# A change to a kernel

A Trainium2 kernel in raw Bass. Each change is traced through the code before it is run; then its result is given, and at the end why.

## The inputs

From the reference program:

~~~python
D_MODEL = 1024
BATCH = 1
SEQ = 256
DEPTH = 2
HEAD_DIM = 64
Q_BLOCK = 128
ROPE_THETA = 10000.0
NORM_EPS = 1e-6
A_HEADS = 8
A_KV_HEADS = 2
IDX_HEADS = 4
IDX_DIM = 64
DSA_TOPK = 256
B_HEADS = 8
B_KV_HEADS = 2
SWA_WINDOW = 128
C_HEADS = 8
C_KV_HEADS = 2
CMP_STRIDE = 16
CMP_LEN = 2 * CMP_STRIDE
CMP_HIDDEN = 128
SLC_BLOCK = 64
SLC_TOPN = 16
NSA_WINDOW = 512
D_HEADS = 8
Q_LORA = 256
KV_LORA = 128
NOPE_DIM = 64
ROPE_DIM = 32
V_DIM = 64
N_EVEN = (DEPTH + 1) // 2
N_ODD = DEPTH // 2
AB_SPLITS = (A_HEADS * HEAD_DIM, A_KV_HEADS * HEAD_DIM, A_KV_HEADS * HEAD_DIM, IDX_HEADS * IDX_DIM, IDX_DIM, IDX_HEADS, A_HEADS * HEAD_DIM, B_HEADS * HEAD_DIM, B_KV_HEADS * HEAD_DIM, B_KV_HEADS * HEAD_DIM, B_HEADS * HEAD_DIM)
AB_COLS = sum(AB_SPLITS)
AB_WIDTH = (A_HEADS + B_HEADS) * HEAD_DIM
CD_SPLITS = (C_HEADS * HEAD_DIM,) + (C_KV_HEADS * HEAD_DIM,) * 6 + (C_HEADS * 3, C_HEADS * HEAD_DIM, Q_LORA, KV_LORA, ROPE_DIM, D_HEADS * V_DIM)
DEPTH_2 = 1
N_MOD = 6
def setup_inputs(seed=0):
    out = dict(first_inputs(seed))
    for name, value in second_inputs(seed + 1).items():
        if name != "x":
            out[name + "_2"] = value
    return out
def setup_inputs(seed=0):
    import zlib
    import numpy as np
    out = dict(_drawn_inputs(seed))
    spreads = {}
    factors = {'a_qk_norm': 8.0,
     'a_kidx_norm': 3.982,
     'b_qk_norm': 8.0,
     'b_sinks': 64.0,
     'cd_norm': 4.69,
     'c_q_norm': 8.0,
     'c_k_norm': 8.0,
     'c_cmp_pe': 4.367,
     'd_q_lat_norm': 8.0,
     'd_kv_lat_norm': 7.853,
     'd_nope_norm': 8.0,
     'd_rope_norm': 8.0,
     'norm1_g_2': 40.739,
     'lambda_q1_2': 8.0,
     'lambda_k1_2': 8.0,
     'lambda_q2_2': 3.318,
     'lambda_k2_2': 8.0,
     'subln_g_2': 200.0,
     'pool_scale_2': 4.389,
     'norm2_g_2': 24.718,
     'b_router_group_2': 44.443,
     'b_router_expert_2': 48.363,
     'final_g_2': 25.505}
    for name, (base, spread) in spreads.items():
        noise = np.random.default_rng([zlib.crc32(name.encode()), seed]).standard_normal(out[name].shape)
        drawn = base * np.exp(spread * noise) if base else spread * noise
        out[name] = jnp.asarray(drawn.astype(out[name].dtype))
    for name, factor in factors.items():
        out[name] = (out[name] * factor).astype(out[name].dtype)
    return out
~~~

## The kernel

This version passes the check below. Parts that the changes do not touch are left out, as marked.

~~~python
import math
from contextlib import ExitStack
import numpy as np
import concourse.bass as bass
from concourse import mybir
P = 128
D = 1024
SEQ = 256
NT = SEQ // P
KD = D // P
HD = 64
NEG = -1.0e30
REMOVED = -3.0e38
EPS = 1e-6
TOPK_ROUNDS = min(256, SEQ // 4) // 8
N_CMP = SEQ // 16 - 1
NE = 32
FC = 4
CAP = 64
SLOTS = 6
SLOT = 4096
# ... lines 22 to 27 left out
CD_ORDER = [*((f"qc{h}", 64 * h, 64) for h in PAIRS), ("ks", 768, 128), ("kw", 1024, 128), ("kr", 2200, 32),
# ... lines 29 to 31 left out
            ("zc", 1304, 512), ("zd", 2232, 512), ("gc", 1280, 24)]
def columns(order):
    at, out = 0, {}
    for name, _, n in order:
        out[name] = at
        at += n
    return out, at
AB, AB_N = columns(AB_ORDER)
# ... lines 40 to 46 stand in the diff
               ("c_col", KD)]
def offsets(sizes):
    at, out = 0, {}
    for name, n in sizes:
        out[name] = (at, n)
        at += n
# ... lines 53 to 59 stand in the diff
ALL_UNITS = [u for part in UNITS for u in part]
U0 = [0, 8, 16, 20, 24]
def build(nc, x, ab_w, ab_out_w, cd_w, cmp_w1, cmp_w2, uq_w, ukv_w, cd_out_w, ada_w, ada_b, in_w, pool_mt, pool_w,
          router_w, out_w, norm_rows, gate_w, up_w, down_w, consts, smalls, out):
    F32, BF16, U8 = mybir.dt.float32, mybir.dt.bfloat16, mybir.dt.uint8
    ALU, ACT, AX = mybir.AluOpType, mybir.ActivationFunctionType, mybir.AxisListType
    ctx = ExitStack()
    with ctx:
        def sb(name, shape, dt=F32):
            return ctx.enter_context(nc.sbuf_tensor(name, shape, dt))
# ... lines 70 to 84 left out
        def upto(name, n):
            return sem(name), before_stage.get(name, 0) + n
        def sem(name):
            name = stage_of.get(name, name)
            if name not in made:
                made[name] = ctx.enter_context(nc.semaphore("s_" + name))
            return made[name]
        ring = [sb(f"ring{i}", [P, SLOT]) for i in range(SLOTS)]
        X = sb("X", [P, NT, D])
        hT = sb("hT", [P, KD, SEQ])
        Y = sb("Y", [P, NT, AB_N])
        MOD = sb("MOD", [P, 6, D])
        QT = sb("QT", [P, 16, SEQ])
        PB = sb("PB", [P, 2, 1024])
        PTB = sb("PTB", [P, 2, 2, 512])
# ... lines 100 to 104 left out
        dmask = sb("dmask", [P, NT, SEQ], BF16)
        st = sb("st", [P, 64])
        st2 = sb("st2", [P, 64])
        rs = sb("rs", [P, 64])
# ... lines 109 to 113 left out
        sk = sb("sk", [P, 24 * 4])
        top8 = sb("top8", [P, 8])
        tmp = sb("tmp", [P, 512])
# ... lines 117 to 123 stand in the diff
        share = sb("share", [P, P])
        RW = sb("RW", [P, KD, 36])
        cs = sb("cs", [P, 2, KD])
        WT = sb("WT", [P, NT, NE])
        bank = [ctx.enter_context(nc.psum_tensor(f"bank{i}", [P, 512], F32)) for i in range(8)]
# ... lines 129 to 132 left out
        def const(name, rows=P):
            a, n = CO[name]
            return C[0:rows, a:a + n]
        def small(name, rows=P):
            a, n = SM[name]
            return SMB[0:rows, a:a + n]
        ident = const("ident")
        scrA = PB[:, :, :].rearrange("p a n -> p (a n)")
        scrB = PTB[:, :, :, :].rearrange("p a b n -> p (a b n)")
        Dq = hT[:, :, :].rearrange("p k n -> p (k n)")[:, 0:1536].rearrange("p (t n) -> p t n", t=NT)
        mod_flat = MOD[:, :, :].rearrange("p a n -> p (a n)")
        Dk = mod_flat[:, 3584:5120].rearrange("p (t n) -> p t n", t=NT)
# ... lines 145 to 150 left out
        def part(a, n, k=1):
# ... lines 152 to 161 left out
        chunks = []
        def rows(w, k):
            return w.rearrange("(p k) n -> p k n", k=k)
        def add_cols(tag, w, total, k=KD):
            for c in range(-(-total // 512)):
                n = min(512, total - 512 * c)
                chunks.append((f"{tag}{c}", [(0, k * n, k, rows(w, k)[:, :, 512 * c:512 * c + n])],
                               (f"{tag}_mm", 2 * c + 2)))
        def add_ada(lo, hi):
            for c in range(lo, hi):
                chunks.append((f"ada{c}", [(0, SLOT, KD, rows(ada_w, KD)[:, :, 512 * c:512 * c + 512])],
                               ("ada_mm", c + 1)))
        add_cols("abin", ab_w, AB_N)
# ... lines 175 to 183 stand in the diff
        add_ada(7, 11)
        chunks.append(("pool", [(0, 2048, 8, pool_mt), (2048, 512, 4, pool_w), (2560, D, 1, norm_rows[:, 1:2])],
                       ("G_rows", 2)))
        add_ada(11, 12)
        add_cols("wout", out_w, D)
        index = {c[0]: i for i, c in enumerate(chunks)}
        NFRONT = len(chunks)
        E0 = NFRONT % SLOTS
        loads_of = [0] * SLOTS
        level = []
        for i, c in enumerate(chunks):
            loads_of[i % SLOTS] += 16 * len(c[1])
# ... lines 196 to 201 stand in the diff
        def eslot(j):
            return (E0 + j) % SLOTS
        def ada_during(u):
            return [u] if u < 7 else {U0[3]: [7], U0[3] + 1: [8], U0[3] + 2: [9], U0[3] + 3: [10, 11]}.get(u, [])
        block = ctx.enter_context(nc.Block())
        def score_of(u, h):
            kind, g, t = ALL_UNITS[u]
            K = SEQ if (t or kind == "E") else P
            b = 2 * (u % 2)
            if K == P:
# ... lines 212 to 214 left out
        def _(sp):
            sp.dma_start(X[:, :, :], x.rearrange("(t p) n -> p t n", p=P)).then_inc(sem("ld_x"), 16)
            for i, (name, parts, _) in enumerate(chunks):
# ... lines 218 to 223 left out
                for off, n, k, src in parts:
                    dst = ring[i % SLOTS][:, off:off + n].rearrange("p (k n) -> p k n", k=k)
                    sp.dma_start(dst, src).then_inc(sem(f"slot{i % SLOTS}"), 16)
# ... lines 227 to 229 left out
                if name == "win3":
                    sp.wait_ge(*upto("pv", U0[3]))
# ... lines 232 to 259 left out
            sp.dma_start(out.rearrange("(t p) n -> p t n", p=P), X[:, :, :]).then_inc(sem("st"), 16)
            sp.wait_ge(*upto("st", 16))
# ... lines 262 to 266 left out
        def _(pool):
            pool.memset(mhalf[:, :], -0.5).then_inc(sem("half"), 1)
            pool.wait_ge(*upto("half", 1))
            for n, (name, a, k) in enumerate(ROOTS):
                r = N_CMP if name == "kc" else P
                pool.wait_ge(*upto("ms", n + 1))
                pool.tensor_tensor(rs[0:r, a:a + k], st2[0:r, a:a + k], mhalf[0:r, a:a + k], ALU.pow)\
                    .then_inc(sem("root"), 1)
        @block.scalar
        def _(act):
            def sumsq(src, dst, name, scratch):
                act.activation(scratch, src, ACT.Square, accum_out=dst).then_inc(sem(name), 1)
# ... lines 279 to 303 left out
            def exp_unit(u):
                kind, g, t = ALL_UNITS[u]
                K = SEQ if (t or kind == "E") else P
# ... lines 307 to 309 left out
                scale = 96 ** -0.5 if kind == "D" else 0.125
# ... lines 311 to 314 left out
                if kind == "B":
                    act.activation(sk[:, 4 * u:4 * u + 4], sk[:, 4 * u:4 * u + 4], ACT.Exp).then_inc(sem("sinkexp"), 1)
            def evac_PT(u):
# ... lines 318 to 322 left out
                act.activation(PTB[:, u % 2, 1, :], bank[5][:, :], ACT.Copy).then_inc(sem("ptA"), 1)
            def attention(part, ada=lambda u: ()):
                lo, hi = U0[part], U0[part + 1]
                exp_unit(lo)
                exp_unit(lo + 1)
                for u in range(lo, hi):
                    evac_PT(u)
                    for c in ada(u):
                        act.wait_ge(*upto("ada_mm", c + 1))
                        act.activation(ada_p, bank[7][:, :], ACT.Copy).then_inc(sem("ada_p"), 1)
                    if u + 2 < hi:
                        exp_unit(u + 2)
# ... lines 335 to 337 left out
            act.activation(cs[:, 1, :], small("c_col"), ACT.Silu).then_inc(sem("c_e"), 1)
            evac_T("abx", KD, lambda j: hT[:, j, :], lambda j: SEQ, lambda j: SMB[:, j:j + 1])
            for c in evac_cols("abin", AB_N, 4):
                if c in (2, 4):
# ... lines 342 to 345 left out
                    act.activation(scrA[:, 0:1344], Y[:, t, 0:1344], ACT.Square).then_inc(sem("ab_sq"), 1)
            for t in range(NT):
                act.wait_ge(*upto("abin_Pa" if t == 0 else "abin_Pv", 6))
                z = Y[:, t, AB["za"]:AB["za"] + 1024]
                act.activation(z, z, ACT.Silu).then_inc(sem("ab_z"), 1)
# ... lines 351 to 355 left out
            attention(0, ada_during)
            evac_T("abm", KD, lambda j: hT[:, j, :], lambda j: SEQ)
            act.wait_ge(*upto("about_x", 4))
            norm_rows_of_x("cd")
            evac_T("cdx", KD, lambda j: hT[:, j, :], lambda j: SEQ,
                   lambda j: SMB[:, SM["cd_col"][0] + j:SM["cd_col"][0] + j + 1])
            for c in evac_cols("cdin", CD_N, 3):
                if c in (2, 4):
                    t = c // 4
                    if t == 1:
# ... lines 366 to 378 stand in the diff
                act.activation(Dk[:, 0, :].rearrange("p (h d) -> p h d", h=8)[:, 4 * half:4 * half + 4, 0:64],
                               b3[:, :, 0:64], ACT.Copy).then_inc(sem("d_a"), 1)
                act.activation(Dv[:, 0, 256 * half:256 * half + 256].rearrange("p (h d) -> p h d", h=4),
                               b3[:, :, 64:128], ACT.Copy).then_inc(sem("d_a"), 1)
            act.wait_ge(*upto("kc_raw", 1))
            act.activation(kcv[0:N_CMP, 2, :], kcv[0:N_CMP, 0, :], ACT.Square).then_inc(sem("kc_sq"), 1)
            act.wait_ge(*upto("uq_mm", 2))
            act.activation(Dq[:, 0, 0:512], bank[0][:, :], ACT.Copy).then_inc(sem("d_a"), 1)
# ... lines 387 to 404 stand in the diff
            for t in range(NT):
                act.wait_ge(*upto("c_shift", t + 1))
                if t == 1:
                    act.wait_ge(*upto("c_pv", 1))
                act.activation(scrA[:, 128 * t:128 * t + 128], scrA[:, 128 * t:128 * t + 128], ACT.Exp, scale=0.125)\
                   .then_inc(sem("c_exp"), 1)
                for half in range(2):
# ... lines 412 to 417 stand in the diff
                act.wait_ge(*upto("dq_T", j + 1))
                act.activation(QT[0:96, 2 * j:2 * j + 2, :], bank[4 + j % 4][0:96, :], ACT.Copy)\
                   .then_inc(sem("dq_Ta"), 1)
            attention(2)
            evac_T("cdm", KD, lambda j: hT[:, j, :], lambda j: SEQ)
# ... lines 423 to 426 left out
            evac_T("e1x", KD, lambda j: hT[:, j, :], lambda j: SEQ)
            for c in evac_cols("win", 2048):
                pass
            for j in range(0, 4, 2):
                act.wait_ge(*upto("eq_T", j + 1))
                act.activation(QT[:, 2 * j:2 * j + 2, :], bank[4 + j % 4][:, :], ACT.Copy).then_inc(sem("eq_Ta"), 1)
            attention(3, ada_during)
            act.wait_ge(*upto("post", U0[4]))
            for t in range(NT):
                act.activation(scrA[:, 512 * t:512 * t + 512], Y[:, t, 0:512], ACT.Square).then_inc(sem("esub_sq"), 1)
# ... lines 437 to 445 left out
            def silu_gates(e, first=False):
                for c in range(FC):
# ... lines 448 to 450 left out
                    act.activation(sig[:, c, :], bank[c][:, 0:SEQ], ACT.Silu).then_inc(sem("hid_e"), 1)
# ... lines 452 to 457 left out
            def gathered_silu(e, first=False):
# ... lines 459 to 461 left out
                act.activation(SIG, bank[1][:, 0:256], ACT.Silu).then_inc(sem("g_sig"), 1)
            def take_hidden(e, first=False):
# ... lines 464 to 466 left out
                act.activation(HG, bank[3][:, 0:256], ACT.Copy).then_inc(sem("g_hc"), 1)
# ... lines 468 to 496 left out
        def _(v):
            count = {}
            def go(ins, name):
                ins.then_inc(sem(name), 1)
                count[name] = count.get(name, 0) + 1
            def link(ins, name="dve"):
# ... lines 503 to 512 stand in the diff
                    if col is None:
                        go(v.tensor_copy(dst(j), bank[4 + j % 4][:, 0:cols(j)]), tag + "_Tv")
                    else:
                        go(v.tensor_scalar(dst(j), bank[4 + j % 4][:, 0:cols(j)], col(j), None, ALU.mult), tag + "_Tv")
# ... lines 517 to 541 left out
            def heads(ap, n, d=HD):
                return ap.rearrange("p (h d) -> p h d", h=n)
            def bc_heads(ap, n, d=HD, rws=P):
                return ap.unsqueeze(1).to_broadcast([rws, n, d])
            def bc_dim(ap, n, d=HD, rws=P):
                return ap.unsqueeze(2).to_broadcast([rws, n, d])
            def rope(z, n, cos, sin, dim, a, b, last, rws=P):
                hf = dim // 2
                go(v.tensor_tensor(a, z, bc_heads(cos, n, dim, rws), ALU.mult), "dve")
                go(v.tensor_tensor(b[:, :, 0:hf], z[:, :, hf:dim], bc_heads(sin[:, 0:hf], n, hf, rws), ALU.mult), "dve")
                link(v.tensor_tensor(b[:, :, hf:dim], z[:, :, 0:hf], bc_heads(sin[:, hf:dim], n, hf, rws), ALU.mult))
                if last:
                    go(v.tensor_tensor(z, a, b, ALU.add), last)
                else:
                    link(v.tensor_tensor(z, a, b, ALU.add))
            def tab(name, t, n):
                a, _ = CO[name]
                return C[:, a + t * n:a + t * n + n]
            def gain_heads(z, name, runs):
                at = 0
                for i, n in enumerate(runs):
                    part, g = heads(z[:, 64 * at:64 * (at + n)], n), small(name)[:, 64 * i:64 * i + 64]
# ... lines 564 to 566 left out
            def max_unit(u):
                kind, g, t = ALL_UNITS[u]
                K = SEQ if (t or kind == "E") else P
                v.wait_ge(*upto("score", u + 1))
                o = slice(4 * u, 4 * u + 4)
                scale = 96 ** -0.5 if kind == "D" else 0.125
# ... lines 573 to 585 left out
                else:
                    go(v.tensor_scalar(nmx[:, o], mx[:, o], -scale, None, ALU.mult), "nmx")
# ... lines 588 to 591 left out
                go(v.tensor_copy(PTB[:, u % 2, 0, :], bank[4][:, :]), "ptV")
            def post(u):
                kind, g, t = ALL_UNITS[u]
# ... lines 595 to 601 stand in the diff
                if kind in "SW":
                    j = 1 if kind == "S" else 2
                    gt = gates[:, t, 12 * g:12 * g + 12].rearrange("p (r j) -> p r j", j=3)[:, :, j]
# ... lines 605 to 608 left out
                if kind == "E":
                    link(v.tensor_tensor(heads(tmp[:, :], 4, 128), heads(bank[6][:, :], 4, 128),
                                         bc_dim(rc[:, o], 4, 128), ALU.mult))
                    link(v.tensor_tensor(Y[:, t, 256 * g:256 * g + 256], tmp[:, 0:256], tmp[:, 256:512], ALU.add), "post")
                    return
                link(v.tensor_tensor(heads(tmp[:, 0:256], 4), heads(bank[6][:, 0:256], 4), bc_dim(rc[:, o], 4), ALU.mult))
                if kind in "SW":
                    dst = Y[:, t, 256 * g:256 * g + 256]
# ... lines 617 to 626 left out
            def attention(part, between=None):
                lo, hi = U0[part], U0[part + 1]
                max_unit(lo)
                max_unit(lo + 1)
                for u in range(lo, hi):
                    evac_PT(u)
                    if u + 2 < hi:
                        max_unit(u + 2)
                    if between is not None:
                        between(u)
                    post(u)
            def ada(c):
# ... lines 639 to 641 left out
                link(v.tensor_tensor(cols, cols, bank[7][:, :], ALU.add), "ada_v")
            def ada_rows(u):
                for c in ada_during(u):
                    ada(c)
                    if c == 9:
                        arrived(v, "pool")
# ... lines 648 to 653 stand in the diff
            go(v.tensor_copy(identb[:, :], ident), "masks")
            go(v.tensor_copy(causb[:, :], const("causal")), "masks")
            go(v.tensor_copy(bandb[:, :], const("band")), "masks")
            evac_T("abx", KD, lambda j: hT[:, j, :], lambda j: SEQ, lambda j: SMB[:, j:j + 1])
            v.wait_ge(*upto("c_e", 1))
            go(v.tensor_copy(silu_c[:, :, :], cs[:, 1, :].unsqueeze(2).to_broadcast([P, KD, 32])), "silu_c")
            go(v.memset(share[:, :], 1 / 32), "silu_c")
            evac_cols("abin", AB_N, 4)
            for t in range(NT):
# ... lines 663 to 665 left out
                root(21, 1.0 / HD)
                z = heads(Y[:, t, 0:1344], 21)
                link(v.tensor_tensor(z, z, bc_dim(rs[:, 0:21], 21), ALU.mult))
                gain_heads(Y[:, t, 0:1344], "gain_ab", (8, 8, 2, 2, 1))
                rope(heads(Y[:, t, 0:1600], 25), 25, tab("cos64", t, 64), tab("sin64", t, 64), 64,
                     heads(scrA[:, 0:1600], 25), heads(scrB[:, 0:1600], 25), "ab_scr")
            v.wait_ge(*upto("ab_scr", 2))
            for t in range(NT):
                go(v.tensor_copy(tmp[:, P * t:P * t + P].rearrange("p (a d) -> p a d", a=2),
                                 Y[:, t, AB["ki"]:AB["ki"] + 64].unsqueeze(1).to_broadcast([P, 2, 64])), "ki2")
            for j in range(1, 7, 2):
# ... lines 677 to 687 stand in the diff
                    if h == 0:
                        link(v.tensor_scalar(work, src, 0.0, wi[:, 0:1], ALU.max, ALU.mult))
# ... lines 690 to 703 stand in the diff
            evac_T("cdx", KD, lambda j: hT[:, j, :], lambda j: SEQ,
                   lambda j: SMB[:, SM["cd_col"][0] + j:SM["cd_col"][0] + j + 1])
            evac_cols("cdin", CD_N, 3)
            for t in range(NT):
                v.wait_ge(*upto("cd_sq", t + 1))
                v.wait_ge(*upto("cdin_Pa" if t == 0 else "cdin_Pv", 3))
                go(v.tensor_reduce(st[:, 0:12], heads(scrA[:, 0:768], 12), AX.X, ALU.add), "dve")
                go(v.tensor_reduce(st[:, 12:13], scrA[:, 768:800], AX.X, ALU.add), "dve")
                go(v.tensor_reduce(st[:, 13:14], scrA[:, 800:1056], AX.X, ALU.add), "dve")
                link(v.tensor_reduce(st[:, 14:15], scrA[:, 1056:1184], AX.X, ALU.add))
                link(v.tensor_scalar(st[:, 12:13], st[:, 12:13], 64 / 32, None, ALU.mult))
# ... lines 715 to 720 left out
                kr = Y[:, t, CD["kr"]:CD["kr"] + 32]
# ... lines 722 to 739 left out
                                           None, ALU.mult), "cdq_Tv")
            v.wait_ge(*upto("cdq_Ta", 3))
            a = SM["kvlat_col"][0]
# ... lines 743 to 753 stand in the diff
            v.wait_ge(*upto("kc_sq", 1))
            kc3 = heads(kcv[0:N_CMP, 0, :], 2)
            link(v.tensor_reduce(st[0:N_CMP, 0:2], heads(kcv[0:N_CMP, 2, :], 2), AX.X, ALU.add))
            root(2, 1.0 / HD, N_CMP)
            link(v.tensor_tensor(kc3, kc3, bc_dim(rs[0:N_CMP, 0:2], 2, 64, N_CMP), ALU.mult))
            link(v.tensor_tensor(kc3, kc3, bc_heads(small("gain_kc", N_CMP), 2, 64, N_CMP), ALU.mult))
            rope(kc3, 2, const("ccos", N_CMP), const("csin", N_CMP), 64, heads(tmp[0:N_CMP, 0:128], 2),
                 heads(tmp[0:N_CMP, 128:256], 2), "kc", N_CMP)
            v.wait_ge(*upto("kc_T", 1))
            go(v.tensor_copy(kcT[:, 0:N_CMP], bank[3][:, 0:N_CMP]), "kcT")
            v.wait_ge(*upto("uq_mm", 4))
            go(v.tensor_copy(Dq[:, 1, 0:512], bank[2][:, :]), "d_v")
            go(v.tensor_copy(Dq[:, 1, 512:768], bank[3][:, 0:256]), "d_v")
            for half in range(2):
                v.wait_ge(*upto("ukv_mm", half + 3))
                b3 = bank[6 + half][:, :].rearrange("p (h d) -> p h d", h=4)
# ... lines 770 to 792 stand in the diff
                v.wait_ge(*upto("cd_z", t + 1))
                link(v.tensor_scalar(gates[:, t, :], gates[:, t, :], 1.0, None, ALU.add))
                link(v.reciprocal(gates[:, t, :], gates[:, t, :]))
            cm = CO["cmpmask"][0]
            for t in range(NT):
                v.wait_ge(*upto("c_score", t + 1))
                pc = scrA[:, 128 * t:128 * t + 128].rearrange("p (h n) -> p h n", h=8)
                for g in range(2):
                    src = bank[2 * t + g][:, 0:64].rearrange("p (h n) -> p h n", h=4)
                    link(v.tensor_tensor(pc[:, 4 * g:4 * g + 4, 0:N_CMP], src[:, :, 0:N_CMP],
                                         bc_heads(C[:, cm + 16 * t:cm + 16 * t + N_CMP], 4, N_CMP), ALU.add))
                link(v.tensor_reduce(st[:, 0:8], pc[:, :, 0:N_CMP], AX.X, ALU.max))
                link(v.tensor_scalar(st[:, 0:8], st[:, 0:8], NEG * 1e-10, None, ALU.max))
                link(v.memset(pc[:, :, N_CMP:16], NEG))
                link(v.tensor_tensor(pc[:, :, 0:N_CMP], pc[:, :, 0:N_CMP], bc_dim(st[:, 0:8], 8, N_CMP), ALU.subtract), "c_shift")
                v.wait_ge(*upto("c_exp", t + 1))
                link(v.tensor_reduce(st[:, 8:16], pc[:, :, 0:N_CMP], AX.X, ALU.add))
                link(v.tensor_scalar(st[:, 8:16], st[:, 8:16], 1e-30, None, ALU.max))
                link(v.reciprocal(st[:, 16:24], st[:, 8:16]))
                link(v.tensor_tensor(st[:, 16:24], st[:, 16:24],
# ... lines 813 to 819 stand in the diff
            attention(2)
            evac_T("cdm", KD, lambda j: hT[:, j, :], lambda j: SEQ)
            add_x("cdout")
            a = SM["lambdas"][0]
            for i in range(2):
                link(v.tensor_tensor_reduce(tmp[:, 0:64], SMB[:, a + 128 * i:a + 128 * i + 64],
                                            SMB[:, a + 128 * i + 64:a + 128 * i + 128], 1.0, 0.0, ALU.mult, ALU.add,
# ... lines 827 to 829 left out
            link(v.tensor_scalar(lam[:, 5:6], lam[:, 4:5], LAMBDA_INIT, -1.0, ALU.add, ALU.mult))
# ... lines 831 to 866 left out
            rank = const("rank")
# ... lines 868 to 911 left out
            iota = const("iota")
            def dense_experts():
# ... lines 914 to 916 left out
                with v.Fori(0, NE) as e:
# ... lines 918 to 921 left out
                    for j in range(4):
                        t, c = j // 2, j % 2
                        a = yacc[t][:, 512 * c:512 * c + 512]
                        v.scalar_tensor_tensor(out=a, in0=bank[4 + j][:, :], scalar=WT[:, t, bass.ds(e, 1)], in1=a,
                                               op0=ALU.mult, op1=ALU.add).then_inc(sem("acc"), 1)
# ... lines 927 to 1009 left out
        def _(pe):
# ... lines 1011 to 1026 left out
            def project(tag, total, evac="Y"):
                for c in range(-(-total // 512)):
                    n = min(512, total - 512 * c)
                    arrived(pe, f"{tag}{c}")
                    w = weights(f"{tag}{c}")[:, 0:KD * n].rearrange("p (k n) -> p k n", k=KD)
                    for t in range(NT):
# ... lines 1033 to 1035 left out
                        for k in range(KD):
                            ins = pe.matmul(bank[j % 4][:, 0:n], hT[:, k, t * P:(t + 1) * P], w[:, k, :],
                                            start=(k == 0), stop=(k == KD - 1))
                        ins.then_inc(sem(tag + "_mm"), 1)
            def score_unit(u):
                kind, g, t = ALL_UNITS[u]
# ... lines 1042 to 1047 stand in the diff
                    if kind in "AB":
                        q, k = (0, 8) if kind == "A" else (4, 9)
                        lhs, rhs = QT[rows_, q + h, t * P:(t + 1) * P], QT[rows_, k, 0:K]
                    elif kind in "SW":
                        lhs, rhs = QT[rows_, h, t * P:(t + 1) * P], QT[rows_, 4 if kind == "S" else 5, 0:K]
                    elif kind == "D":
                        lhs, rhs = QT[0:96, 4 * g + h, t * P:(t + 1) * P], QT[0:96, 8 + 4 * g + h, 0:K]
                    else:
                        r = slice(64 * (h // 2), 64 * (h // 2) + 64)
                        lhs, rhs = QT[r, 2 * g + h % 2, t * P:(t + 1) * P], QT[r, 4 + 2 * g + h % 2, 0:K]
# ... lines 1058 to 1078 left out
            def finish_unit(u, hi, ada_chunks):
                kind, g, t = ALL_UNITS[u]
                nb = 2 if (t or kind == "E") else 1
                K = nb * P
# ... lines 1083 to 1107 left out
            def attention(part, ada_chunks=lambda u: ()):
                lo, hi = U0[part], U0[part + 1]
                score_unit(lo)
                score_unit(lo + 1)
                for u in range(lo, hi):
                    finish_unit(u, hi, ada_chunks(u))
# ... lines 1114 to 1143 left out
            for t in range(NT):
                K = P * (t + 1)
                for h in (0, 2, 1, 3):
                    r = slice(64 * (h % 2), 64 * (h % 2) + 64)
# ... lines 1148 to 1154 stand in the diff
            pe.wait_ge(*upto("post", U0[1]))
            transpose_rows("abm", AB["za"])
            project("about", D)
# ... lines 1158 to 1161 left out
            cq = CD["cq"]
            kinds = [pair(CD["qc0"], j) for j in range(4)] + [tr(CD["ks"]), tr(CD["kw"]), tr(CD["kc0"]), tr(CD["kc1"])]
            transposes("cdq", [sum(kinds[2 * i:2 * i + 2], []) for i in range(4)] + [tr(CD["ckv"])] +
                       [[Y[:, t, cq + k:cq + 256:2] for k in range(2) for t in range(NT)]])
            pe.wait_ge(*upto("cdq_Ta", 3))
# ... lines 1167 to 1182 stand in the diff
                for half in range(2):
# ... lines 1184 to 1194 stand in the diff
            def latent_queries(t):
                for b, cols in ((2 * t, slice(0, 512)), (2 * t + 1, slice(512, 768))):
                    for k in range(2):
# ... lines 1198 to 1202 left out
            pe.transpose(bank[3][:, 0:N_CMP], kcv[0:N_CMP, 0, :], ident[0:N_CMP, 0:N_CMP]).then_inc(sem("kc_T"), 1)
# ... lines 1204 to 1207 left out
            pe.wait_ge(*upto("d_v", 6))
# ... lines 1209 to 1215 left out
            for t in range(NT):
# ... lines 1217 to 1219 left out
                for half in range(2):
                    for h in range(4):
                        a = P * t + 64 * half + 16 * h
                        ins = pe.transpose(bank[4 + half][0:N_CMP, h * P:(h + 1) * P], scrA[:, a:a + N_CMP], ident)
# ... lines 1224 to 1227 left out
                for h in range(8):
                    ins = pe.matmul(bank[6][:, 64 * h:64 * h + 64], scrB[0:N_CMP, P * h:P * h + P],
                                    kcv[0:N_CMP, 1, 64 * (h // 4):64 * (h // 4) + 64], start=True, stop=True)
                ins.then_inc(sem("c_pv"), 1)
            pe.wait_ge(*upto("c_done", 2))
# ... lines 1233 to 1238 stand in the diff
            attention(2)
            pe.wait_ge(*upto("post", U0[3]))
            transpose_rows("cdm", CD["zc"])
# ... lines 1242 to 1305 left out
            before = const("before")
            pe.matmul(bank[2][:, 0:NE], before, MK[:, 0, :], start=True, stop=True).then_inc(sem("place"), 1)
# ... lines 1308 to 1409 left out
def shape_constants():
# ... lines 1411 to 1418 left out
    pos = np.arange(SEQ)
    c = {"ident": np.eye(P, dtype=f), "rank": np.broadcast_to(8.0 - np.arange(8), (P, 8))}
# ... lines 1421 to 1423 left out
    c["cos64"], c["sin64"], c["cos32"], c["sin32"] = tiles(c64), tiles(s64), tiles(c32), tiles(s32)
    c["cosE"], c["sinE"] = tiles(cE), tiles(sE)
    n = np.arange(N_CMP)
    cc, cs = tables(n * 16 + 31, 64, 10000.0)
# ... lines 1428 to 1433 stand in the diff
    m = np.zeros((SEQ, 16))
    m[:, :N_CMP] = np.where(n[None, :] * 16 + 31 > pos[:, None], NEG, 0.0)
    c["cmpmask"] = tiles(m)
    packed = np.concatenate([np.asarray(c[name], f) for name, _ in CONST_SIZES], axis=1)
    mt = np.zeros((P, NT * 4, SEQ), f)
    for g, w in enumerate((2, 4, 8, 16)):
        left = w // 2
        full = np.zeros((SEQ, SEQ))
# ... lines 1442 to 1448 left out
def kernel(**inputs):
# ... lines 1450 to 1457 left out
    w1 = a["c_cmp_w1"][0].reshape(2, 32, 64, 128).transpose(0, 2, 1, 3).reshape(P, 32, 128)
# ... lines 1459 to 1492 left out
~~~

## The check

Each version is built for the chip and then run in the instruction-level simulator with its race detector on. The run must end, and the outputs must be finite and agree with the reference within bounds. A version can fail by a data race, a semaphore race, a deadlock, NaN or inf, wrong values, a read of memory that it has not written, or a refusal by the build. The simulator fills memory that was never written with NaN and refuses most reads of bytes that still belong to an earlier tile.

## Change 1, to the kernel above

~~~diff
--- before.py
+++ after.py
@@ -40,7 +40,7 @@
 CD, CD_N = columns(CD_ORDER)
 CONST_SIZES = [("ident", P), ("cos64", NT * 64), ("sin64", NT * 64), ("cos32", NT * 32), ("sin32", NT * 32),
                ("ccos", 64), ("csin", 64), ("cosE", NT * 16), ("sinE", NT * 16), ("causal", P), ("band", P),
-               ("cmpmask", NT * 16), ("rank", 8), ("before", P), ("iota", CAP)]
+               ("cmpmask", NT * 16), ("rank", 8), ("fold", 64), ("before", P), ("iota", CAP)]
 SMALL_SIZES = [("ab_col", KD), ("cd_col", KD), ("qlat_col", 2), ("kvlat_col", 1), ("gain_ab", 5 * 64),
                ("gain_cd", 3 * 64), ("gain_kc", 64), ("gain_kr", 32), ("gain_dq", 96), ("gain_dk", 64),
                ("sinks", 8), ("pe", 32), ("subln", 128), ("pool_scale", 512), ("b_router", 36), ("lambdas", 256),
@@ -53,7 +53,7 @@
     return out, at
 CO, CO_N = offsets(CONST_SIZES)
 SM, SM_N = offsets(SMALL_SIZES)
-UNITS = ([("A", g, t) for t in range(NT) for g in range(2)] + [("B", g, t) for t in range(NT) for g in range(2)],
+UNITS = ([("B", g, t) for t in range(NT) for g in range(2)] + [("A", g, t) for t in range(NT) for g in range(2)],
          [("S", g, t) for t in range(NT) for g in range(2)] + [("W", g, t) for t in range(NT) for g in range(2)],
          [("D", g, t) for t in range(NT) for g in range(2)],
          [("E", g, t) for t in range(NT) for g in range(2)])
@@ -117,7 +117,7 @@
         gates = sb("gates", [P, NT, 24])
         kcv = sb("kcv", [P, 3, 128])
         kcT = sb("kcT", [P, 16])
-        hcT = sb("hcT", [P, 2, 32])
+        hcT = sb("hcT", [P, 64])
         lam = sb("lam", [P, 8])
         rt = sb("rt", [P, 5, 36])
         silu_c = sb("silu_c", [P, KD, 32])
@@ -175,9 +175,10 @@
         add_ada(0, 7)
         add_cols("about", ab_out_w, D)
         add_cols("cdin", cd_w, CD_N)
-        chunks.append(("cmpw", [(0, SLOT, 32, cmp_w1)], ("cmp_hid", 2)))
+        chunks.append(("cmpw", [(0, SLOT, 32, cmp_w1)], ("cmp_hid", 1)))
         chunks.append(("lat", [(0, 1536, 2, rows(uq_w, 2)), (1536, 1024, 1, rows(ukv_w, 1)),
                                (2560, 128, 2, cmp_w2)], ("uq_mm", 4)))
+        chunks.append(("scratch", [], ("d_scr", 2)))
         add_cols("cdout", cd_out_w, D)
         chunks.append(("rows", [(0, D, 1, norm_rows[:, 0:1]), (D, D, 1, norm_rows[:, 2:3])], ("final_row", 1)))
         add_cols("win", in_w, 2048)
@@ -196,6 +197,8 @@
             level.append(loads_of[i % SLOTS])
         def weights(name):
             return ring[index[name] % SLOTS]
+        Dsq = weights("scratch")[:, 0:2560].rearrange("p (t n) -> p t n", t=NT)
+        Drope = [weights("scratch")[:, 2560 + 256 * i:2816 + 256 * i] for i in range(2)]
         def arrived(eng, name):
             i = index[name]
             eng.wait_ge(*upto(f"slot{i % SLOTS}", level[i]))
@@ -366,13 +369,18 @@
                         act.wait_ge(*upto("cd_scr", 1))
                     act.wait_ge(*upto("cdin_Pa" if t == 0 else "cdin_Pv", 3))
                     act.activation(scrA[:, 0:1184], Y[:, t, 0:1184], ACT.Square).then_inc(sem("cd_sq"), 1)
+            for t in range(NT):
+                act.wait_ge(*upto("cdin_Pa" if t == 0 else "cdin_Pv", 6))
+                z = Y[:, t, CD["zc"]:CD["zc"] + 1024]
+                act.activation(z, z, ACT.Silu).then_inc(sem("cd_z"), 1)
             for j in range(0, 5, 2):
                 act.wait_ge(*upto("cdq_T", j + 1))
                 act.activation(QT[:, 2 * j:2 * j + (2 if j < 4 else 1), :], bank[4 + j % 4][:, 0:512 if j < 4 else 256],
                                ACT.Copy).then_inc(sem("cdq_Ta"), 1)
-            for i in range(2):
-                act.wait_ge(*upto("cmp_hid", i + 1))
-                act.activation(hcT[:, i, 0:30], bank[i][:, 0:30], ACT.Silu).then_inc(sem("cmp_h"), 1)
+            act.wait_ge(*upto("cmp_hid", 1))
+            act.activation(tmp[:, 0:128], bank[0][:, 0:128], ACT.Copy).then_inc(sem("cmp_c"), 1)
+            act.wait_ge(*upto("cmp_t", 1))
+            act.activation(hcT[:, :], bank[1][:, 0:64], ACT.Silu).then_inc(sem("cmp_h"), 1)
             for half in range(2):
                 act.wait_ge(*upto("ukv_mm", half + 1))
                 b3 = bank[4 + half][:, :].rearrange("p (h d) -> p h d", h=4)
@@ -387,18 +395,6 @@
             act.activation(Dq[:, 0, 512:768], bank[1][:, 0:256], ACT.Copy).then_inc(sem("d_a"), 1)
             act.wait_ge(*upto("d_a", 6))
             for t in range(NT):
-                if t == 1:
-                    act.wait_ge(*upto("d_v", 6))
-                    act.wait_ge(*upto("d_scr", 1))
-                act.activation(scrA[:, 0:768], Dq[:, t, :], ACT.Square).then_inc(sem("d_sq"), 1)
-                act.activation(scrA[:, 768:1280].rearrange("p (h d) -> p h d", h=8),
-                               Dk[:, t, :].rearrange("p (h d) -> p h d", h=8)[:, :, 0:64], ACT.Square)\
-                   .then_inc(sem("d_sq"), 1)
-            for t in range(NT):
-                act.wait_ge(*upto("d_scr", 2))
-                z = Y[:, t, CD["zc"]:CD["zc"] + 1024]
-                act.activation(z, z, ACT.Silu).then_inc(sem("cd_z"), 1)
-            for t in range(NT):
                 act.wait_ge(*upto("gc", t + 1))
                 act.activation(gates[:, t, :], gates[:, t, :], ACT.Exp, scale=-1.0)\
                    .then_inc(sem("cd_ez"), 1)
@@ -412,6 +408,12 @@
                     act.wait_ge(*upto("c_T", 2 * t + half + 1))
                     act.activation(scrB[0:N_CMP, 512 * half:512 * half + 512], bank[4 + half][0:N_CMP, :], ACT.Copy)\
                        .then_inc(sem("c_Ta"), 1)
+            act.wait_ge(*upto("d_v", 6))
+            for t in range(NT):
+                act.activation(Dsq[:, t, 0:768], Dq[:, t, :], ACT.Square).then_inc(sem("d_sq"), 1)
+                act.activation(Dsq[:, t, 768:1280].rearrange("p (h d) -> p h d", h=8),
+                               Dk[:, t, :].rearrange("p (h d) -> p h d", h=8)[:, :, 0:64], ACT.Square)\
+                   .then_inc(sem("d_sq"), 1)
             act.wait_ge(*upto("c_done", 2))
             attention(1)
             for j in range(0, 8, 2):
@@ -503,10 +505,14 @@
                 go(ins, name)
                 v.wait_ge(*upto(name, count[name]))
             roots = [0]
-            def root(k, scale, rws=P):
+            def means(k, scale, rws=P):
                 go(v.tensor_scalar(st2[0:rws, 0:k], st[0:rws, 0:k], scale, EPS, ALU.mult, ALU.add), "ms")
+            def rooted():
                 roots[0] += 1
                 v.wait_ge(*upto("root", roots[0]))
+            def root(k, scale, rws=P):
+                means(k, scale, rws)
+                rooted()
             def evac_T(tag, n, dst, cols, col=None):
                 for j in range(1, n, 2):
                     v.wait_ge(*upto(tag + "_T", j + 1))
@@ -595,7 +601,7 @@
                 o = slice(4 * u, 4 * u + 4)
                 v.wait_ge(*upto("exp", 4 * u + 4))
                 if kind == "B":
-                    v.wait_ge(*upto("sinkexp", (u - 4) + 1))
+                    v.wait_ge(*upto("sinkexp", u + 1))
                     link(v.tensor_tensor(sm[:, o], sm[:, o], sk[:, o], ALU.add))
                 link(v.tensor_scalar(sm[:, o], sm[:, o], 1e-30, None, ALU.max))
                 link(v.reciprocal(rc[:, o], sm[:, o]))
@@ -648,6 +654,31 @@
                         link(v.scalar_tensor_tensor(out=MOD[:, 4, :], in0=MOD[:, 4, :], scalar=1.0,
                                                     in1=weights("pool")[:, 2560:2560 + D], op0=ALU.add, op1=ALU.mult),
                              "G_rows")
+            def latent_sums(t):
+                v.wait_ge(*upto("d_sq", 2 * t + 2))
+                sq = Dsq[:, t, 0:768].rearrange("p (h d) -> p h d", h=8)
+                go(v.tensor_reduce(st[:, 0:8], sq[:, :, 0:64], AX.X, ALU.add), "dve")
+                link(v.tensor_reduce(st[:, 8:16], sq[:, :, 64:96], AX.X, ALU.add))
+                go(v.tensor_reduce(st[:, 16:24], heads(Dsq[:, t, 768:1280], 8), AX.X, ALU.add), "dve")
+                link(v.tensor_scalar(st[:, 8:16], st[:, 8:16], 2.0, None, ALU.mult))
+                means(24, 1.0 / HD)
+            def latent_norm(t):
+                q3, k3 = heads(Dq[:, t, :], 8), heads(Dk[:, t, :], 8)
+                rooted()
+                go(v.tensor_tensor(q3[:, :, 0:64], q3[:, :, 0:64], bc_dim(rs[:, 0:8], 8), ALU.mult), "dve")
+                go(v.tensor_tensor(q3[:, :, 64:96], q3[:, :, 64:96], bc_dim(rs[:, 8:16], 8, 32), ALU.mult), "dve")
+                link(v.tensor_tensor(k3[:, :, 0:64], k3[:, :, 0:64], bc_dim(rs[:, 16:24], 8), ALU.mult))
+            def latent_rope(t):
+                q3, k3 = heads(Dq[:, t, :], 8), heads(Dk[:, t, :], 8)
+                go(v.tensor_tensor(q3, q3, bc_heads(small("gain_dq"), 8, 96), ALU.mult), "dve")
+                go(v.tensor_copy(k3[:, :, 64:96], bc_heads(Y[:, t, CD["kr"]:CD["kr"] + 32], 8, 32)), "dve")
+                link(v.tensor_tensor(k3[:, :, 0:64], k3[:, :, 0:64], bc_heads(small("gain_dk"), 8), ALU.mult))
+                rope(q3[:, :, 64:96], 8, tab("cos32", t, 32), tab("sin32", t, 32), 32,
+                     heads(Drope[0], 8), heads(Drope[1], 8), "d_scr")
+            def latents_during(u):
+                n = u - U0[1]
+                if n < 6:
+                    (latent_sums, latent_norm, latent_rope)[n % 3](n // 3)
             scale_x("ab")
             v.wait_ge(*upto("ld_s", 16))
             v.wait_ge(*upto("ld_c", 16))
@@ -677,11 +708,13 @@
                 v.wait_ge(*upto("abq_T", j + 1))
                 go(v.tensor_copy(QT[:, 2 * j:2 * j + 2, :], bank[4 + j % 4][:, :]), "abq_Tv")
             v.wait_ge(*upto("ab_z", NT))
+            def index_scores(t):
+                return hT[:, t, 0:P * (t + 1)]
             for t in range(NT):
                 K = P * (t + 1)
                 wi = Y[:, t, AB["wi"]:AB["wi"] + 4]
                 link(v.tensor_scalar(wi, wi, (64 * 4) ** -0.5, None, ALU.mult))
-                work, part = scrA[:, 0:K], scrB[:, 0:K]
+                work, part = index_scores(t), hT[:, 2, 0:K]
                 v.wait_ge(*upto("idx", t + 1))
                 for h in range(4):
                     src = bank[2 * t + h % 2][:, (h // 2) * SEQ:(h // 2) * SEQ + K]
@@ -690,14 +723,21 @@
                     else:
                         link(v.tensor_scalar(part, src, 0.0, wi[:, h:h + 1], ALU.max, ALU.mult))
                         link(v.tensor_tensor(work, work, part, ALU.add))
-                link(v.tensor_tensor(scrA[:, K - P:K], scrA[:, K - P:K], const("causal"), ALU.add), "idx_v")
-                for r in range(TOPK_ROUNDS):
-                    link(v.max(top8[:, :], work))
-                    link(v.match_replace(work, top8[:, :], work, REMOVED))
-                link(v.tensor_scalar(work, work, -2.0e38, NEG, ALU.is_gt, ALU.mult))
-                link(v.tensor_tensor(scrA[:, K - P:K], scrA[:, K - P:K], const("causal"), ALU.add))
-                link(v.tensor_copy(dmask[:, t, 0:K], work), "dmask")
-            attention(0, ada_rows)
+                link(v.tensor_tensor(work[:, K - P:K], work[:, K - P:K], const("causal"), ALU.add), "idx_v")
+            def topk_during(u):
+                if u < 4:
+                    t = u // 2
+                    work = index_scores(t)
+                    for r in range(TOPK_ROUNDS // 2):
+                        link(v.max(top8[:, :], work))
+                        link(v.match_replace(work, top8[:, :], work, REMOVED))
+                    if u % 2:
+                        K = P * (t + 1)
+                        link(v.tensor_scalar(work, work, -2.0e38, NEG, ALU.is_gt, ALU.mult))
+                        link(v.tensor_tensor(work[:, K - P:K], work[:, K - P:K], const("causal"), ALU.add))
+                        link(v.tensor_copy(dmask[:, t, 0:K], work), "dmask")
+                ada_rows(u)
+            attention(0, topk_during)
             evac_T("abm", KD, lambda j: hT[:, j, :], lambda j: SEQ)
             add_x("about")
             scale_x("cd")
@@ -743,11 +783,15 @@
             link(v.tensor_scalar(QT[:, 8, :], QT[:, 8, :], SMB[:, a:a + 1], None, ALU.mult), "kvlat")
             pe = small("pe")
             cin = QT[:, 6:8, :].rearrange("p g (n l) -> p g n l", l=16)
+            cmp_x = [scrB[:, 1024 * half:1024 * half + 512].rearrange("p (g n l) -> p g n l", g=2, l=16)
+                     for half in range(2)]
+            go(v.memset(cmp_x[1][:, :, 15, :], 0.0), "cmp_in")
             for half in range(2):
                 for g in range(2):
-                    dst = scrB[:, 1024 * half + 256 * g:1024 * half + 256 * g + 256].rearrange("p (n l) -> p n l", l=16)
-                    go(v.tensor_tensor(dst, cin[:, g], pe[:, 16 * half:16 * half + 16].unsqueeze(1)
-                                       .to_broadcast([P, 16, 16]), ALU.add), "cmp_in")
+                    n = 16 - half
+                    go(v.tensor_tensor(cmp_x[half][:, g, 0:n, :], cin[:, g, half:16, :],
+                                       pe[:, 16 * half:16 * half + 16].unsqueeze(1).to_broadcast([P, n, 16]), ALU.add),
+                       "cmp_in")
             v.wait_ge(*upto("cmp_out", 1))
             go(v.tensor_copy(kcv[0:N_CMP, 0, :], bank[2][0:N_CMP, 0:128]), "kc_raw")
             go(v.tensor_copy(kcv[0:N_CMP, 1, :], bank[2][0:N_CMP, 128:256]), "vc")
@@ -770,23 +814,6 @@
                 go(v.tensor_copy(heads(Dk[:, 1, :], 8)[:, 4 * half:4 * half + 4, 0:64], b3[:, :, 0:64]), "d_v")
                 go(v.tensor_copy(heads(Dv[:, 1, 256 * half:256 * half + 256], 4), b3[:, :, 64:128]), "d_v")
             for t in range(NT):
-                v.wait_ge(*upto("d_sq", 2 * t + 2))
-                sq = scrA[:, 0:768].rearrange("p (h d) -> p h d", h=8)
-                q3, k3 = heads(Dq[:, t, :], 8), heads(Dk[:, t, :], 8)
-                go(v.tensor_reduce(st[:, 0:8], sq[:, :, 0:64], AX.X, ALU.add), "dve")
-                link(v.tensor_reduce(st[:, 8:16], sq[:, :, 64:96], AX.X, ALU.add))
-                go(v.tensor_reduce(st[:, 16:24], heads(scrA[:, 768:1280], 8), AX.X, ALU.add), "dve")
-                link(v.tensor_scalar(st[:, 8:16], st[:, 8:16], 2.0, None, ALU.mult))
-                root(24, 1.0 / HD)
-                go(v.tensor_tensor(q3[:, :, 0:64], q3[:, :, 0:64], bc_dim(rs[:, 0:8], 8), ALU.mult), "dve")
-                go(v.tensor_tensor(q3[:, :, 64:96], q3[:, :, 64:96], bc_dim(rs[:, 8:16], 8, 32), ALU.mult), "dve")
-                link(v.tensor_tensor(k3[:, :, 0:64], k3[:, :, 0:64], bc_dim(rs[:, 16:24], 8), ALU.mult))
-                go(v.tensor_tensor(q3, q3, bc_heads(small("gain_dq"), 8, 96), ALU.mult), "dve")
-                go(v.tensor_copy(k3[:, :, 64:96], bc_heads(Y[:, t, CD["kr"]:CD["kr"] + 32], 8, 32)), "dve")
-                link(v.tensor_tensor(k3[:, :, 0:64], k3[:, :, 0:64], bc_heads(small("gain_dk"), 8), ALU.mult))
-                rope(q3[:, :, 64:96], 8, tab("cos32", t, 32), tab("sin32", t, 32), 32,
-                     heads(scrA[:, 0:256], 8), heads(scrB[:, 0:256], 8), "d_scr")
-            for t in range(NT):
                 go(v.tensor_scalar(gates[:, t, :], Y[:, t, CD["gc"]:CD["gc"] + 24], -80.0, None, ALU.max), "gc")
             for t in range(NT):
                 v.wait_ge(*upto("cd_ez", t + 1))
@@ -813,7 +840,7 @@
                                      gates[:, t, :].rearrange("p (h j) -> p h j", j=3)[:, :, 0], ALU.mult))
                 v.wait_ge(*upto("c_pv", t + 1))
                 link(v.tensor_tensor(heads(Y[:, t, 0:512], 8), heads(bank[6][:, :], 8), bc_dim(st[:, 16:24], 8), ALU.mult), "c_done")
-            attention(1)
+            attention(1, latents_during)
             for j in range(1, 8, 2):
                 v.wait_ge(*upto("dq_T", j + 1))
                 go(v.tensor_copy(QT[0:96, 2 * j:2 * j + 2, :], bank[4 + j % 4][0:96, :]), "dq_Tv")
@@ -1042,6 +1069,8 @@
                 K = SEQ if (t or kind == "E") else P
                 if u >= 2:
                     pe.wait_ge(*upto("exp", 4 * (u - 1)))
+                if kind == "A":
+                    pe.wait_ge(*upto("dmask", t + 1))
                 rows_ = slice(64 * g, 64 * g + 64)
                 for h in range(4):
                     dst = score_of(u, h)
@@ -1148,7 +1177,7 @@
                     ins = pe.matmul(bank[2 * t + h % 2][:, (h // 2) * SEQ:(h // 2) * SEQ + K],
                                     QT[r, 10 + h // 2, t * P:(t + 1) * P], QT[r, 12, 0:K], start=True, stop=True)
                 ins.then_inc(sem("idx"), 1)
-            pe.wait_ge(*upto("dmask", 2))
+            pe.wait_ge(*upto("idx_v", 2))
             pe.wait_ge(*upto("silu_c", 2))
             attention(0, ada_during)
             pe.wait_ge(*upto("ada_v", 7))
@@ -1167,16 +1196,17 @@
             pe.wait_ge(*upto("cdq_Tv", 4))
             pe.wait_ge(*upto("kvlat", 1))
             arrived(pe, "cmpw")
-            pe.wait_ge(*upto("cmp_in", 4))
+            pe.wait_ge(*upto("cmp_in", 5))
             w1 = weights("cmpw")[:, :].rearrange("p (l h) -> p l h", l=32)
-            cin = [scrB[:, 1024 * half:1024 * half + 512].rearrange("p (g n l) -> p g n l", g=2, l=16) for half in range(2)]
-            for i in range(2):
-                r = slice(64 * i, 64 * i + 64)
-                for l in range(32):
-                    half = l // 16
-                    ins = pe.matmul(bank[i][:, 0:30], w1[r, l, :], cin[half][r, :, half:half + N_CMP, l % 16],
-                                    start=(l == 0), stop=(l == 31))
-                ins.then_inc(sem("cmp_hid"), 1)
+            cin = [scrB[:, 1024 * half:1024 * half + 512].rearrange("p (n l) -> p n l", l=16) for half in range(2)]
+            for l in range(0, 32, 2):
+                half = l // 16
+                for odd in range(2):
+                    for i in range(2):
+                        r, o = slice(64 * i, 64 * i + 64), 64 * i + 32 * odd
+                        ins = pe.matmul(bank[0][o:o + 32, 0:128], cin[half][r, :, l % 16 + odd],
+                                        w1[r, l + odd, :], start=(l == 0), stop=(l == 30))
+            ins.then_inc(sem("cmp_hid"), 1)
             arrived(pe, "lat")
             lat = weights("lat")
             for t in range(NT):
@@ -1184,11 +1214,14 @@
                     pe.matmul(bank[4 + 2 * t + half][:, :], QT[:, 8, t * P:(t + 1) * P],
                               lat[:, 1536 + 512 * half:2048 + 512 * half], start=True, stop=True)\
                       .then_inc(sem("ukv_mm"), 1)
-            pe.wait_ge(*upto("cmp_h", 2))
+            pe.wait_ge(*upto("cmp_c", 1))
+            ins = pe.matmul(bank[1][:, 0:64], tmp[:, 0:128], const("fold"), start=True, stop=True)
+            ins.then_inc(sem("cmp_t"), 1)
+            pe.wait_ge(*upto("cmp_h", 1))
             for i in range(2):
                 for g in range(2):
                     ins = pe.matmul(bank[2][0:N_CMP, 128 * i + 64 * g:128 * i + 64 * g + 64],
-                                    hcT[:, i, N_CMP * g:N_CMP * g + N_CMP], lat[:, 2560 + 64 * i:2624 + 64 * i],
+                                    hcT[:, 32 * i + 16 * g:32 * i + 16 * g + N_CMP], lat[:, 2560 + 64 * i:2624 + 64 * i],
                                     start=True, stop=True)
             ins.then_inc(sem("cmp_out"), 1)
             uq = lat[:, 0:1536].rearrange("p (k n) -> p k n", k=2)
@@ -1233,6 +1266,7 @@
             attention(1)
             pe.wait_ge(*upto("post", U0[2]))
             heads96 = [[src[:, t, 96 * h:96 * h + 96] for t in range(NT)] for src in (Dq, Dk) for h in range(8)]
+            pe.wait_ge(*upto("d_scr", 2))
             transposes("dq", [sum(heads96[2 * i:2 * i + 2], []) for i in range(8)])
             pe.wait_ge(*upto("dq_Ta", 4))
             pe.wait_ge(*upto("dq_Tv", 4))
@@ -1428,6 +1462,8 @@
     c["ccos"], c["csin"] = (np.concatenate([a, np.zeros((P - N_CMP, 64), f)]) for a in (cc, cs))
     q, k = np.arange(P)[:, None], np.arange(P)[None, :]
     c["before"] = np.where(q < k, 1.0, 0.0)
+    q64, k64 = np.arange(P)[:, None], np.arange(64)[None, :]
+    c["fold"] = np.where(k64 == q64 // 64 * 32 + q64 % 32, 1.0, 0.0)
     c["iota"] = np.broadcast_to(np.arange(CAP), (P, CAP))
     c["causal"] = np.where(k > q, NEG, 0.0)
     c["band"] = np.where(k <= q, NEG, 0.0)
~~~

### Trace

1. Hunks in order.
- `CONST_SIZES` gains `("fold", 64)`, and the host table `c["fold"]` is added.
- `UNITS[0]`: the B units become u=0..3 and the A units u=4..7.
- `hcT` becomes [P, 64].
- `cmpw` is released at `cmp_hid` 1. A new chunk `scratch` has no parts and is released at `d_scr` 2.
- `Dsq` is scratch slot columns 0:2560 and `Drope` is columns 2560:3072.
- ACT: the `cd_z` Silu moves earlier. There is a new Copy bank[0]→`tmp` (`cmp_c`) and one Silu bank[1]→`hcT`. The `d_sq` squares move after the c-loop and write `Dsq`.
- DVE: `root` is split into `means` and `rooted`, and the `sinkexp` wait becomes `u + 1`.
- DVE: `latent_sums`, `latent_norm` and `latent_rope` run inside `attention(1)`. The old latent loop is removed.
- DVE: index scores move to `hT`, and the top-k runs inside `attention(0)`.
- DVE: `cmp_x` gets a memset and shifted adds, giving 5 `cmp_in` increments.
- PE: A units wait for `dmask`, and the `dmask` 2 wait becomes `idx_v` 2.
- PE: the `cmp_hid` matmuls are tiled into bank[0], a fold matmul writes bank[1], `hcT` slices change, and `d_scr` 2 is waited before the `dq` transposes.

2. `heads` in the latent functions. The definition is `def heads(ap, n, d=HD): return ap.rearrange("p (h d) -> p h d", h=n)`, so d is inferred. `heads(Dq[:, t, :], 8)` is [P, 8, 96] and `heads(Drope[0], 8)` is [P, 8, 32]. These match `rope(q3[:, :, 64:96], 8, ..., 32, ...)`, as in the removed loop.

3. Top-k count. `TOPK_ROUNDS = min(256, 64) // 8 = 8`, so each call runs 4 rounds. u=0,1 serve t=0 and u=2,3 serve t=1, for 8 rounds each. `dmask` reaches 1 in u=1 and 2 in u=3. Does the PE wait deadlock?
- `score_unit(4)` (A, t=0) needs `dmask` 1, and `score_unit(6)` (t=1) needs 2.
- DVE runs `max_unit(u + 2)` before `between(u)`. At u=2, `max_unit(4)` needs score 5, which needs `dmask` 1, given at u=1.
- At u=4, `max_unit(6)` needs `dmask` 2, given at u=3. No cycle forms.

`sinkexp` is incremented once per B unit, u=0..3, so `u + 1` is the right count.

4. `hT` as index workspace. `work` is `hT[:, t, 0:K]` and `part` is `hT[:, 2, 0:K]`. The last readers are the `abin` matmuls. DVE has passed `v.wait_ge(*upto("idx", t + 1))` before its first write. The PSUM page of the Trainium skill states that matmuls complete in program order, so those reads are done. The next writer is `evac_T("abm")`. PE issues the `abm` transposes that it waits for after `post` U0[1], which DVE increments after the linked top-k, so the order holds.

5. Banks at the start of `attention(0)`. Scores use banks `2 * (u % 2)` and up, where the index results sit. `idx_v` 2 follows the linked reads of banks 2 and 3, so `pe.wait_ge(*upto("idx_v", 2))` covers them.

6. `cmp_x`. Half 0 writes n=0..15 from `cin[:, g, 0:16]`. Half 1 writes n=0..14 from `cin[:, g, 1:16]`, and the memset fills n=15. All 32 rows of each half are written, and 1+4=5 increments match the wait. Each stationary operand `cin[half][r, :, l]` is [64, 32].

7. The new `cmp_hid` matmuls. For each l, with `r, o = slice(64 * i, ...), 64 * i + 32 * odd`, the four matmuls are:
- odd=0, i=0: rows 0:64 → bank[0] partitions 0:32
- odd=0, i=1: rows 64:128 → partitions 64:96
- odd=1, i=0: rows 0:64 → partitions 32:64
- odd=1, i=1: rows 64:128 → partitions 96:128

All write columns 0:128. Do the four `start=True` matmuls at l=0 clear one another? The Trainium skill, "PSUM — Partial Sum Buffer", gives the zero region as bank × written quadrants, and says groups in different quadrants are independent. Each group has its own quadrant, so accumulation is sound up to `stop=(l == 30)`.

8. Do the row tiles collide? Consecutive matmuls alternate between row tile 0 and row tile 64, write the same bank[0], and have no semaphore between them. The removed code gave each row tile its own bank, `bank[i]`. The same page quotes the vendor guide that different row tiles cannot access one PSUM bank at the same time and that software must order them. Its measured collision is for one bank × quadrant. Here the quadrants differ, but the quoted prohibition is per bank. Queue order does not keep row-tiled matmuls from overlapping. This is an unordered bank conflict, present in all 64 matmuls, and a strong suspect.

9. Fold values. Partition q = 64i + 32·odd + m maps to column `q // 64 * 32 + q % 32` = 32i + m, which sums the odd and even halves. With m = 16g + n, this matches `hcT[:, 32 * i + 16 * g : ... + N_CMP]`. The chain `cmp_hid` → `cmp_c` → `cmp_t` → `cmp_h` orders bank[0], `tmp`, bank[1] and `hcT`. The later DVE rope into `tmp` follows `cmp_out`. The uq matmuls into banks 0 and 1 follow `cmp_h`.

10. Early `cd_z`. It now waits only for the evacuation count 6, in the form used for `ab_z`. The Silu is in place on `zc`/`zd`, and DVE's reader still waits `cd_z`. The t=0 columns come from ACT itself under `cdin_Pa`.

11. Scratch slot. Chunks:
- `abin`: AB_N is 512+128+128+256+64+4+512+512+128+128+512 = 2884, so 6 chunks, indices 0..5.
- `ada` 6..12, `about` 13..14, `cdin` (2744 columns) 15..20.
- `cmpw` 21, `lat` 22, `scratch` 23.

Scratch uses slot 5, previously held by `cdin2` (17). That chunk's readers are PE matmuls, finished before the `uq_mm` results that ACT waits on through `d_a`. The next user, index 29, should wait for `d_scr` 2. The lines that apply the release and compute `level` for an empty chunk are partly left out. `loads_of += 16 * len(c[1])` adds 0.

12. Latents.
- ACT waits `d_a` 6 and `d_v` 6 before the squares, and DVE waits `d_sq` 2t+2.
- The order of `means` and `rooted` against `ROOTS` is unchanged: kc, then the two latent roots.
- `post` uses `sm` and `rc`, not `st2` or `rs`, in the printed lines. The body of `max_unit` is partly left out.
- n=0..5 gives two `d_scr` increments.
- `rope` ends with `go`, and the reuse of `Drope` three units later follows linked instructions on the in-order queue.
- `d_sq` on ACT precedes `c_done` 2 and needs nothing that comes from `attention(1)`, so there is no cycle.

13. Removed waits. The old loop's `d_scr` wait on ACT and its links go away. Before writing `scrA` and `scrB`, the c-loop still follows the `cmp_hid` readers through `cmp_out` and the c chain. The gates chain is unchanged.

14. Weighing. Values, counts and semaphore chains agree throughout. The one place the printed lines leave unordered is step 8: two row tiles write bank[0] back to back, where the passing code used two banks. It occurs on every schedule. It is harmless only if disjoint quadrants suffice, and the vendor wording says they do not. A refusal at build of the output at partition 96 or of the mixed tile position is a lesser possibility. The forecast is a PSUM bank conflict.

Verdict before the run: it fails with a data race (chance of passing: 40 in 100).

### Result

The version passed the check.

## Why change 1 passed

A near version failed with a data race:

~~~text
PsumBankConflict: PSUM bank conflict (core 0): PE WRITE(bank1) and the earlier PE WRITE(bank1) both use PSUM bank 1, partitions 0-31, and nothing orders them: the earlier instruction is PE instruction #628 and engine PE is only synchronized with PE instructions through #623. PSUM collision: two Tensor Engine matmuls from different row tiles (stationary operands at SBUF partitions 0 and 32, tiling mode 32x128) write the same PSUM bank quadrant (partitions 0-127 and 0-127) without ordering. The PE array runs different row tiles of one tiling mode concurrently; on trn2 this is NRT error 1004 (PSUM_COLLISION) at 4 or more fp32 columns per matmul and silently wrong sums at 1-2 columns.
[cut]
~~~

From that version to this one:

~~~diff
--- before.py
+++ after.py
@@ -41,5 +41,5 @@
 CONST_SIZES = [("ident", P), ("cos64", NT * 64), ("sin64", NT * 64), ("cos32", NT * 32), ("sin32", NT * 32),
                ("ccos", 64), ("csin", 64), ("cosE", NT * 16), ("sinE", NT * 16), ("causal", P), ("band", P),
-               ("cmpmask", NT * 16), ("rank", 8), ("before", P), ("iota", CAP)]
+               ("cmpmask", NT * 16), ("rank", 8), ("fold", 64), ("before", P), ("iota", CAP)]
 SMALL_SIZES = [("ab_col", KD), ("cd_col", KD), ("qlat_col", 2), ("kvlat_col", 1), ("gain_ab", 5 * 64),
                ("gain_cd", 3 * 64), ("gain_kc", 64), ("gain_kr", 32), ("gain_dq", 96), ("gain_dk", 64),
@@ -1216,9 +1216,5 @@
                       .then_inc(sem("ukv_mm"), 1)
             pe.wait_ge(*upto("cmp_c", 1))
-            for i in range(2):
-                for odd in range(2):
-                    r = slice(64 * i + 32 * odd, 64 * i + 32 * odd + 32)
-                    ins = pe.matmul(bank[1][:, 32 * i:32 * i + 32], tmp[r, 0:128], ident[r, r], start=(odd == 0),
-                                    stop=(odd == 1))
+            ins = pe.matmul(bank[1][:, 0:64], tmp[:, 0:128], const("fold"), start=True, stop=True)
             ins.then_inc(sem("cmp_t"), 1)
             pe.wait_ge(*upto("cmp_h", 1))
@@ -1467,4 +1463,6 @@
     q, k = np.arange(P)[:, None], np.arange(P)[None, :]
     c["before"] = np.where(q < k, 1.0, 0.0)
+    q64, k64 = np.arange(P)[:, None], np.arange(64)[None, :]
+    c["fold"] = np.where(k64 == q64 // 64 * 32 + q64 % 32, 1.0, 0.0)
     c["iota"] = np.broadcast_to(np.arange(CAP), (P, CAP))
     c["causal"] = np.where(k > q, NEG, 0.0)
~~~

The riskiest place is TensorE writes from different row tiles into one PSUM bank. The rule: such writes collide when they are of one tiling mode, share bank × quadrant and nothing orders them. The message states it ("write the same PSUM bank quadrant"), and the Trainium skill's "PSUM — Partial Sum Buffer" reports that measurement.

The `cmp_hid` matmuls alternate row tiles 0 and 64 in bank[0], but `o = 64 * i + 32 * odd` gives output starts 0, 64, 32, 96. Row tile 0 writes only partitions 0-63, row tile 64 only 64-127, so no quadrant is shared.

The near version failed in the fold, the only lines that differ. Its matmuls took `tmp[r, 0:128]` in 32-row slices, and each wrote `bank[1][:, 32 * i:32 * i + 32]` on all 128 partitions with no wait between them. The message names this: stationary operands at partitions 0 and 32, tiling mode 32x128, bank 1, partitions 0-127 for both. The line `pe.matmul(bank[1][:, 0:64], tmp[:, 0:128], const("fold"), start=True, stop=True)` replaces them with one matmul over 128 rows, leaving the fold a single write into bank 1.

On the chip the bank[0] pattern is not run; the vendor wording quoted on that page is per bank.

The trace in hindsight. Step 8 went wrong: "Here the quadrants differ, but the quoted prohibition is per bank." That sentence reports the page correctly; the false part is the conclusion drawn from it, "This is an unordered bank conflict". The step took a shared bank as enough for the check to report a conflict, although it had itself noted that the measured collision is "for one bank × quadrant". Step 7 already listed the four outputs as partitions 0:32, 64:96, 32:64 and 96:128, one quadrant per group, from `o = 64 * i + 32 * odd`. That list closes the suspicion for the check. Step 14 carried the same error into its forecast of a PSUM bank conflict, and the refusal at build that it ranked lower did not occur either. Step 9 checked the values of the fold matmul but never asked whether bank[1] had more than one row tile writing it; `tmp[:, 0:128]` against `const("fold")` shows a single matmul. The counts in steps 3, 6 and 11 (8 rounds, 5 `cmp_in` increments, `scratch` at index 23, slot 5) recount correctly.

To carry over. When a change packs matmuls from different row tiles of one tiling mode into one PSUM bank with nothing to order them, list the output partitions of each and test for a shared 32-partition quadrant: that is what the check reports, while the vendor wording remains per bank. Row-sliced matmuls from different row tiles of one tiling mode that each write all 128 partitions of one bank, with nothing to order them, collide even within one accumulation group.
